# A change to a kernel

A Trainium2 kernel in raw Bass. Each change is traced through the code before it is run; then its result is given, and at the end why.

## The inputs

From the reference program:

~~~python
D_MODEL = 2048
BATCH = 1
SEQ = 256
DEPTH = 1
EPS = 1e-6
NEG_INF = -1e30
FORCE = 1e9
ROPE_THETA = 500000.0
Q_BLOCK = 128
MLA_HEADS = 16
MLA_NOPE = 128
MLA_ROPE = 64
MLA_QK = MLA_NOPE + MLA_ROPE
MLA_V = 128
MLA_Q_RANK = 512
MLA_KV_RANK = 512
NSA_HEADS = 16
NSA_GROUPS = 4
NSA_HPG = NSA_HEADS // NSA_GROUPS
NSA_DK = 192
NSA_DV = 128
NSA_ROPE = NSA_DK // 4
CMP_LEN = 32
CMP_STRIDE = 16
CMP_HIDDEN_K = 4 * NSA_DK
CMP_HIDDEN_V = 4 * NSA_DV
SLC_LEN = 64
SLC_TOPK = 16
WINDOW = 512
SLC_Q_CHUNK = 32
N_BRANCHES = 2
D_FF = -(-8 * D_MODEL // (3 * 256)) * 256
IN_SIZES = (
    MLA_Q_RANK, MLA_KV_RANK, MLA_ROPE,
    NSA_HEADS * NSA_DK,
    NSA_GROUPS * NSA_DK, NSA_GROUPS * NSA_DV,
    NSA_GROUPS * NSA_DK, NSA_GROUPS * NSA_DV,
    NSA_GROUPS * NSA_DK, NSA_GROUPS * NSA_DV,
    NSA_HEADS * 3,
    N_BRANCHES * D_MODEL,
)
D_IN = sum(IN_SIZES)
kernel_name = "hybrid_mla_nsa_gated_swiglu"
~~~

The reference program's inputs, by name, type and shape:

~~~text
x: float32 [1, 256, 2048]
attn_norm_g: float32 [1, 2048]
w_in: float32 [1, 2048, 12144]
mla_q_lat_g: float32 [1, 512]
mla_kv_lat_g: float32 [1, 512]
mla_w_uq: float32 [1, 512, 3072]
mla_w_uk: float32 [1, 512, 2048]
mla_w_uv: float32 [1, 512, 2048]
mla_q_norm_g: float32 [1, 192]
mla_k_norm_g: float32 [1, 192]
nsa_q_norm_g: float32 [1, 192]
nsa_k_norm_g: float32 [1, 3, 192]
cmp_pe_k: float32 [1, 32, 192]
cmp_pe_v: float32 [1, 32, 128]
cmp_k_w1: float32 [1, 6144, 768]
cmp_k_b1: float32 [1, 768]
cmp_k_w2: float32 [1, 768, 192]
cmp_k_b2: float32 [1, 192]
cmp_v_w1: float32 [1, 4096, 512]
cmp_v_b1: float32 [1, 512]
cmp_v_w2: float32 [1, 512, 128]
cmp_v_b2: float32 [1, 128]
w_proj_mla: float32 [1, 2048, 2048]
w_proj_nsa: float32 [1, 2048, 2048]
w_out: float32 [1, 2048, 2048]
ffn_norm_g: float32 [1, 2048]
w_ffn_gate: float32 [1, 2048, 5632]
w_ffn_up: float32 [1, 2048, 5632]
w_ffn_down: float32 [1, 5632, 2048]
~~~

## The kernel

This version passes the check below. Parts that the changes do not touch are left out, as marked.

~~~python
from contextlib import ExitStack, nullcontext
import concourse.bass as bass
from concourse import mybir
F32 = mybir.dt.float32
F32R = mybir.dt.float32r
BF16 = mybir.dt.bfloat16
ALU = mybir.AluOpType
ACT = mybir.ActivationFunctionType
AXX = mybir.AxisListType.X
P = 128
D = 2048
SEQ = 256
TT = SEQ // P
KD = D // P
EPS = 1e-6
HEADS, GROUPS = 16, 4
HPG = HEADS // GROUPS
DK, DV = 192, 128
RANK = 512
MLA_NOPE, MLA_ROT, NSA_ROT = 128, 64, 48
CMP_LEN, CMP_STRIDE = 32, 16
NCMP = (SEQ - CMP_LEN) // CMP_STRIDE + 1
CROWS = GROUPS * NCMP
HID_K, HID_V = 4 * DK, 4 * DV
HALF = DK // 2
D_FF = -(-8 * D // (3 * 256)) * 256
KF = D_FF // P
N = 512
# ... lines 29 to 36 stand in the diff
O_VC = O_KC + GROUPS * DK
O_KS = O_VC + GROUPS * DV
# ... lines 39 to 41 left out
O_GN = O_VW + GROUPS * DV
O_GM = O_GN + HEADS * 3
# ... lines 44 to 50 stand in the diff
                 weight=None, col=None, lhs=None, chunk=None, m=None, width=None, rows=None, step=0, start=0,
                 first=False, last=False, off=None, w=None, c0=None, c1=None, h=None):
        self.kind, self.kinds, self.bank, self.which, self.tile, self.pair = kind, kinds, bank, which, tile, pair
        self.slot, self.job, self.lo, self.hi, self.h = slot, job, lo, hi, h
        self.weight, self.col, self.lhs, self.chunk, self.m, self.width, self.rows = weight, col, lhs, chunk, m, width, rows
        self.step, self.start, self.first, self.last = step, start, first, last
        self.off, self.w, self.c0, self.c1 = off, w, c0, c1
        self.base, self.per, self.ahead = {}, {}, None
class Phase:
    def __init__(self, steps, times=1):
        self.steps, self.times = steps, times
# ... lines 62 to 80 left out
def count(s, i, kind, more=0):
    n, per = s.base.get(kind, 0) + more, s.per.get(kind, 0)
    return i * per + n if per else n
def wait(eng, sem, value):
    if isinstance(value, int) and value <= 0:
        return
    eng.wait_ge(sem, value)
# ... lines 88 to 94 left out
def weave(units, extras):
    steps = []
    for k, u in enumerate(units):
        steps.append(u)
        steps += extras.get(k, [])
    for k in sorted(extras):
        if k >= len(units):
            steps += extras[k]
# ... lines 103 to 121 stand in the diff
        if 1 <= k <= njobs:
            st.append(Step("turn_probs", ("turn_probs",), which=which, job=k - 1))
    return extras
def merge_extras(*many):
    out = {}
    for e in many:
        for k, v in e.items():
            out.setdefault(k, []).extend(v)
    return out
def schedule():
    phases = [Phase([Step("setup", ("fill",))] +
                    [Step("turn_x", ("fill", "sfill"), pair=c, bank=c % 4) for c in range(KD // 2)])]
    b = tile_units("A", "w_in", O_KC, "x", KD, N, 2) + [done("A", "kv", off=0, w=N)]
    b += tile_units("B", "w_in", O_KC + N, "x", KD, N, 2) + [done("B", "kv", off=N, w=N)]
    b += tile_units("A", "w_in", O_KC + 2 * N, "x", KD, 256, 4) + [done("A", "kv", off=2 * N, w=256)]
    krg = tile_units("B", "kr_gates", 0, "x", KD, MLA_ROT + 3 * HEADS, 8)
    b += krg + [done("B", "krg")]
    cq = tile_units("A", "w_in", 0, "x", KD, N, 2)
    b += weave(cq, {0: [Step("turn_kc", ("fill",), slot=0)], 1: [Step("turn_kc", ("fill",), slot=1)],
                    2: [Step("turn_kc", ("fill",), slot=2), Step("turn_vc", ("fill",), slot=0)],
                    3: [Step("turn_vc", ("fill",), slot=1), Step("flat", ("flat",), which="v")], 4: [Step("turn_kc", ("fill",), slot=3)],
                    5: [Step("flat", ("flat",), which="k0")], 6: [Step("flat", ("flat",), which="k1")]})
# ... lines 144 to 150 stand in the diff
    c += weave(fk, {0: [done("B", "hidden_v")],
                    20: [Step("turn_hidden", ("fill", "sfill"), c0=6, c1=10)]})
    ckv = tile_units("B", "w_in", RANK, "x", KD, N, 2)
    w2v = tile_units("A", "cmp_v_w2", 0, "hv", HID_V // P, DV, 4)
    w2k = tile_units("A", "cmp_k_w2", 0, "hk", HID_K // P, DK, 3)
# ... lines 156 to 163 stand in the diff
    u = tile_units("A", "mla_w_uk", 0, "ckv", 4, N, 2, step=N)
    u += tile_units("B", "mla_w_uq", 0, "cq", 4, 2 * DK, 2, step=4 * DK)
# ... lines 166 to 202 stand in the diff
        u += tile_units("B", "w_proj_nsa", 0, "on", KD, N, 2, step=N, start=0 if not back else N)
        ex = {7: [done("A", "gate_n")], 15: [Step("done_y_n", ("tileB", "merged"), bank="B", tile=back)]}
# ... lines 205 to 211 left out
    for n in range(NT):
        bank = "AB"[n % 2]
        what, t = ("turn_h", n - 1) if n else ("turn_merged", NT - 1)
        ex = {k + 1: [Step(what, ("fill", "sfill"), pair=k, tile=t)] for k in range(2)}
# ... lines 216 to 218 left out
        u = tile_units("A", "w_ffn_gate", 0, "x", KD, N, 2, step=N, start=N if back else 0)
        u += tile_units("B", "w_ffn_up", 0, "x", KD, N, 2, step=N, start=N if back else 0)
        ex = {7: [Step("done_ff_gate", ("tileA", "ff"), bank="A")], 15: [done("B", "ff_up")]}
# ... lines 222 to 232 left out
        bank = "AB"[n % 2]
        u = tile_units(bank, "w_ffn_down", n * N, "ff", KF, N, 2)
        ex = {2: [Step("turn_ff", ("fill", "sfill"), pair=0, tile=FT - 1)], 3: [Step("turn_ff", ("fill", "sfill"), pair=1, tile=FT - 1)]} if n == 0 else {}
# ... lines 236 to 238 left out
def build(nc, A, out):
    PH = schedule()
    with ExitStack() as ctx:
# ... lines 242 to 244 left out
        def at(name, shape, dt, off):
# ... lines 246 to 251 left out
        def sb(name, shape, dt=F32):
            return at(name, shape, dt, base[0])
# ... lines 254 to 256 left out
        xT_hi = sb("xT_hi", [P, KD, SEQ], F32R)
        xT_lo = sb("xT_lo", [P, KD, SEQ], F32R)
# ... lines 259 to 285 stand in the diff
            return at(name, shape, dt, FIXED + int(kb * KB))
        latT = [[over(f"lat{w}_{p}", [P, 4, SEQ], F32R, 4 * (2 * w + k)) for k, p in enumerate(("hi", "lo"))] for w in range(2)]
        x_sb = over("x_sb", [P, TT, D], F32, 16)
# ... lines 289 to 292 left out
        fv = [over(f"fv_{p}", [P, CMP_LEN, CROWS], F32R, 46 + 7.5 * k) for k, p in enumerate(("hi", "lo"))]
        lat = over("lat", [P, TT, 2, RANK], F32, 61)
        kv = over("kv", [P, TT, 1280], F32, 69)
        kc_turned = over("kc_turned", [HALF, GROUPS, 2, SEQ], F32, 79)
# ... lines 297 to 302 stand in the diff
        hT = [over(f"hT_{p}", [P, 10, CROWS], F32R, 84 + 2.5 * k) for k, p in enumerate(("hi", "lo"))]
        kc = over("kc", [CROWS, DK], F32, 89)
# ... lines 305 to 307 left out
        qk_m = over("qk_m", [P, TT, 8, DK], F32, 64)
        qkT_m = over("qkT_m", [HALF, 8, 2 * SEQ], F32, 76)
        v_m = over("v_m", [P, TT, HPG, DV], F32, 92)
        on = [over(f"on_{p}", [P, HEADS, SEQ], F32R, 64 + 16 * k) for k, p in enumerate(("hi", "lo"))]
        qkT_n = over("qkT_n", [HALF, 6, 2 * SEQ], F32, 0)
        v_n = over("v_n", [P, TT, 2, DV], F32, 12)
        qk_n = over("qk_n", [P, TT, 6, DK], F32, 96)
# ... lines 315 to 320 left out
        ps = [ctx.enter_context(nc.psum_tensor(f"ps{b}", [P, 512], F32)) for b in range(8)]
        BANK = {"A": (ps[0], ps[1]), "B": (ps[2], ps[3])}
        S, TP, OP, QT = ps[4], ps[5], ps[6], ps[7]
        rx, hrx, msx = small[:, 0:2], small[:, 2:4], small[:, 4:6]
        ms, rs = small[:, 8:24], small[:, 24:40]
        mhalf = small[:, 40:56]
        mx, nm, sm, rc = small[:, 56:59], small[:, 59:62], small[:, 62:65], small[:, 65:68]
        hss, rh, rh2 = small[:, 72:80], small[:, 80:82], small[:, 82:84]
# ... lines 329 to 334 stand in the diff
        x_in = [sem(f"x_in{q}") for q in range(NT)]
        xt_in = sem("xt_in")
# ... lines 337 to 339 left out
        free = {"A": sem("freeA"), "B": sem("freeB")}
        filled, fill_hi, fill_out = sem("filled"), sem("fill_hi"), sem("fill_out")
        ms_ready, rstd_ready, scaled, roped = sem("ms_ready"), sem("rstd_ready"), sem("scaled"), sem("roped")
# ... lines 343 to 345 left out
        scored, negmax, exped, probs = sem("scored"), sem("negmax"), sem("exped"), sem("probs_ready")
        turned, pt_out, valued, o_hi, o_free = sem("turned"), sem("pt_out"), sem("valued"), sem("o_hi"), sem("o_free")
# ... lines 348 to 430 left out
        def split_hi(act, s, i, more, rows, n):
            k = slot_of(s, more)
            act.wait_ge(loaded[k], load_count(s, i, more))
            wait(act, used, count(s, i, "unit", more + 1 - RING))
            nc.scalar.activation(whi[0:rows, k, 0:n], raw[0:rows, k, 0:n], ACT.Copy).then_inc(hi_made, 1)
        def split_lo(dve, s, i, more, rows, n):
            k = slot_of(s, more)
            wait(dve, hi_made, count(s, i, "unit", more + 1))
            nc.vector.tensor_tensor(wlo[0:rows, k, 0:n], raw[0:rows, k, 0:n], whi[0:rows, k, 0:n].bitcast(F32),
# ... lines 440 to 447 stand in the diff
                (rows_sb[0:KD, :], A["attn_norm_g"].rearrange("(c p) -> c p", p=P)),
                (rows_sb[KD:2 * KD, :], A["ffn_norm_g"].rearrange("(c p) -> c p", p=P)),
# ... lines 450 to 465 left out
            def copy(dst, src, **kw):
                return nc.scalar.activation(dst, src, ACT.Copy, **kw)
# ... lines 468 to 474 left out
            for s, i in walk(act, PH):
# ... lines 476 to 548 left out
                elif k in ("done_nsa_k", "done_nsa_q"):
                    act.wait_ge(used, count(s, i, "unit"))
                    h0 = 4 if k == "done_nsa_k" else s.h
                    for t in range(TT):
                        ins = copy(qk_n[:, t, h0:h0 + 2, :], BANK[s.bank][t][:, 0:2 * DK].rearrange("p (h n) -> p h n", h=2),
                                   scale=rx[:, t:t + 1])
                    ins.then_inc(free[s.bank], 1)
                elif k == "done_nsa_v":
                    act.wait_ge(used, count(s, i, "unit"))
                    for t in range(TT):
                        ins = copy(v_n[:, t, :, :], BANK[s.bank][t][:, 0:2 * DV].rearrange("p (h n) -> p h n", h=2),
                                   scale=rx[:, t:t + 1])
                    ins.then_inc(free[s.bank], 1)
                elif k == "done_gate_m":
# ... lines 563 to 565 left out
                    ins.then_inc(free[s.bank], 1)
                elif k == "done_gate_n":
                    act.wait_ge(used, count(s, i, "unit"))
# ... lines 569 to 586 stand in the diff
                    if s.which == "mla":
                        copy(pT[:, 0:3 * P], TP[:, 0:3 * P]).then_inc(pt_out, 1)
                    else:
                        copy(pT[:, 0:3 * P], TP[:, 0:3 * P])
                        copy(pT[0:CROWS, 3 * P:4 * P], TP[0:CROWS, 3 * P:4 * P]).then_inc(pt_out, 1)
                elif k == "values":
                    if s.last:
# ... lines 594 to 596 left out
                        copy(o[:, bass.ds(i * HPG + r, 1), :].rearrange("p a n -> p (a n)"), OP[:, 0:SEQ]).then_inc(o_hi, 1)
                elif k == "turn_merged":
                    hi = mT[0]
                    c0 = (i * 4 if s.tile is None else s.tile * 4) + 2 * s.pair
# ... lines 601 to 626 left out
            act.wait_ge(stored, 16 * NT)
        @block.vector
        def _(dve):
            def fence():
                nc.vector.drain()
            def turn_split(s, i, src, hi, lo, gain=None):
                wait(dve, fill_hi, count(s, i, "sfill", 1))
                for c in range(src.shape[1]):
                    if gain is None:
                        ins = nc.vector.tensor_tensor(lo[:, c, :], src[:, c, :], hi[:, c, :].bitcast(F32), ALU.subtract)
                    else:
# ... lines 638 to 653 stand in the diff
            first = True
            for s, i in walk(dve, PH):
# ... lines 656 to 663 left out
                elif k == "setup":
                    dve.wait_ge(filled, 1)
# ... lines 666 to 685 left out
                elif k == "flat":
# ... lines 687 to 702 left out
                    if s.which == "v":
                        hi, lo = fv[0][:], fv[1][:]
                    else:
                        hi, lo = fk[0][:, c::2, :], fk[1][:, c::2, :]
                    nc.vector.tensor_tensor(lo, flat[0:n], hi.bitcast(F32), ALU.subtract).then_inc(flat_out, 1)
                elif k == "lat_a":
# ... lines 709 to 718 stand in the diff
                        ins = nc.vector.scalar_tensor_tensor(out=lat[:, t, s.which, :], in0=lat[:, t, s.which, :], scalar=rs[:, t:t + 1],
                                                             in1=g_lat[:, s.which, :], op0=ALU.mult, op1=ALU.mult)
                    ins.then_inc(scaled, 1)
# ... lines 722 to 724 left out
                elif k in ("done_hidden_k", "done_hidden_v"):
                    kk = k[-1]
                    c0, n = (0, HID_K) if kk == "k" else (HID_K, HID_V)
# ... lines 728 to 739 left out
                    nc.vector.tensor_tensor(a, a, x, ALU.mult).then_inc(made["arg_" + kk], 1)
# ... lines 741 to 743 left out
                    nc.vector.tensor_tensor(x, a, x, ALU.mult).then_inc(made["hidden_" + kk], 1)
                    fence()
                elif k == "turn_hidden":
                    n = s.c1 - s.c0
                    wait(dve, fill_hi, count(s, i, "sfill", 1))
                    nc.vector.tensor_tensor(hT[1][:, s.c0:s.c1, :], QT[:, 0:n * CROWS].rearrange("p (c n) -> p c n", c=n),
                                            hT[0][:, s.c0:s.c1, :].bitcast(F32), ALU.subtract).then_inc(fill_out, 1)
                elif k == "done_cmp_k":
# ... lines 752 to 758 stand in the diff
                    nc.vector.tensor_tensor(v_c[:], BANK[s.bank][0][0:CROWS, 0:DV], b2[:, DK:], ALU.add).then_inc(free[s.bank], 1)
                elif k == "cmp_norm":
# ... lines 761 to 764 left out
                    hw = NSA_ROT // 2
                    x1, x2 = kc[:, 0:hw], kc[:, hw:2 * hw]
                    t = [rot[0:CROWS, 2, 32 * q:32 * q + hw] for q in range(4)]
                    for q, (xx, cs) in enumerate(((x1, cos_c), (x2, sin_c), (x2, cos_c), (x1, sin_c))):
                        nc.vector.tensor_tensor(t[q], xx, cs[:], ALU.mult)
# ... lines 770 to 813 stand in the diff
                    n = 2 if s.which == "mla" else 3
# ... lines 815 to 824 left out
                    nc.vector.tensor_scalar(Pb[:, P:3 * P], Pb[:, P:3 * P], rc[:, 1:2], None, ALU.mult).then_inc(probs, 1)
# ... lines 826 to 846 left out
                elif k == "done_y_n":
# ... lines 848 to 853 left out
                    nc.vector.tensor_tensor(mt[:], mt[:], m, ALU.add).then_inc(made["merged"], 1)
                elif k == "turn_merged":
                    c0 = (i * 4 if s.tile is None else s.tile * 4) + 2 * s.pair
                    turn_split(s, i, FB[s.pair][:, :].rearrange("p (c n) -> p c n", c=2), mT[0][:, bass.ds(c0, 2), :], mT[1][:, bass.ds(c0, 2), :])
                elif k == "done_h":
# ... lines 859 to 863 left out
                    ins.then_inc(free[s.bank], 1)
# ... lines 865 to 871 stand in the diff
                               gcols[:, KD + c0:KD + c0 + 2])
                elif k == "h_norm":
                    nc.vector.tensor_reduce(msh, hss.rearrange("p (t n) -> p t n", t=TT), AXX, ALU.add)
                    fence()
                    nc.vector.tensor_scalar(msh, msh, 1.0 / D, EPS, ALU.mult, ALU.add).then_inc(h_ms, 1)
# ... lines 877 to 879 left out
                    nc.vector.tensor_tensor(hs2, rh, rh2, ALU.mult).then_inc(h_rstd, 1)
# ... lines 881 to 883 left out
                        ins = nc.vector.scalar_tensor_tensor(out=ft[:, t, :], in0=ft[:, t, :], scalar=1.0, in1=BANK["A"][t][:, :],
                                                             op0=ALU.add, op1=ALU.mult)
# ... lines 886 to 890 left out
                        ins = nc.vector.scalar_tensor_tensor(out=ft[:, t, :], in0=ft[:, t, :], scalar=hs2[:, t:t + 1], in1=BANK["B"][t][:, :],
                                                             op0=ALU.mult, op1=ALU.mult)
                    ins.then_inc(free["B"], 1)
                elif k == "turn_ff":
                    c0 = (i * 4 if s.tile is None else s.tile * 4) + 2 * s.pair
                    turn_split(s, i, FB[s.pair][:, :].rearrange("p (c n) -> p c n", c=2), fT[0][:, bass.ds(c0, 2), :], fT[1][:, bass.ds(c0, 2), :])
                elif k == "done_down":
# ... lines 898 to 901 left out
                    ins.then_inc(free[s.bank], 1)
        @block.gpsimd
        def _(pool):
            def fence():
# ... lines 906 to 911 stand in the diff
            rsqrt(rx, msx, TT).then_inc(x_rstd, 1)
            pool.wait_ge(const, 16 * (NCONST - NFIRST))
# ... lines 914 to 920 stand in the diff
                    rsqrt(rs[0:CROWS, 0:1], ms[0:CROWS, 0:1], 1, CROWS).then_inc(cmp_rstd, 1)
# ... lines 922 to 948 stand in the diff
                return nc.tensor.transpose(dst, src, ident[0:rows, 0:rows])
# ... lines 950 to 954 left out
            for s, i in walk(pe, PH):
                k = s.kind
                if k in PAIRED:
                    pe.wait_ge(fill_out, count(s, i, "fill", -1))
                elif "fill" in s.kinds and k not in ("setup", "turn_x"):
                    pe.wait_ge(fill_out, count(s, i, "fill"))
# ... lines 961 to 994 left out
                elif k == "turn_x":
                    pe.wait_ge(x_in[s.pair // 2], 16)
                    pe.wait_ge(fill_out, max(1, count(s, i, "fill") - 3))
                    turn_pair(x_sb, 2 * s.pair * P, FB[s.bank]).then_inc(filled, 1)
                elif k == "turn_kc":
                    pe.wait_ge(free["A"], 2)
                    pe.wait_ge(free["B"], 1)
# ... lines 1002 to 1005 left out
                    ins.then_inc(filled, 1)
# ... lines 1007 to 1013 stand in the diff
                    for c in range(s.c0, s.c1):
                        ins = turn(QT[:, (c - s.c0) * CROWS:(c - s.c0 + 1) * CROWS], hid[:, c * P:(c + 1) * P], CROWS)
                    ins.then_inc(filled, 1)
                elif k == "turn_cmp":
                    pe.wait_ge(cmp_normed, 1)
# ... lines 1019 to 1035 stand in the diff
                    mm(S[:, 0:P], identb[:], maskb[:], start=True, stop=False)
                    mm(S[:, 2 * P:3 * P], identb[:], maskb[:], start=False, stop=False)
# ... lines 1038 to 1046 left out
                        ins = mm(S[:, P:3 * P], q[1], T[:, kk, c * SEQ:(c + 1) * SEQ], start=False, stop=c == 1)
                    ins.then_inc(scored, 1)
# ... lines 1049 to 1054 stand in the diff
                        ins = turn(TP[0:CROWS, 3 * P:4 * P], Pb[:, 3 * P:3 * P + CROWS])
                    ins.then_inc(turned, 1)
                elif k == "values":
                    pe.wait_ge(pt_out, count(s, i, "values", 1))
# ... lines 1059 to 1062 left out
                    if start:
                        pe.wait_ge(o_free, count(s, i, "head", 1))
# ... lines 1065 to 1076 left out
                    pe.wait_ge(free["AB"[s.tile % 2]], count(s, i, "tile" + "AB"[s.tile % 2]))
                    turn_pair(h, s.tile * N + 2 * s.pair * P, FB[s.pair]).then_inc(filled, 1)
                elif k == "turn_ff":
                    pe.wait_ge(free["B"], count(s, i, "tileB"))
# ... lines 1081 to 1122 left out
~~~

## The check

Each version is built for the chip and then run in the instruction-level simulator with its race detector on. The run must end, and the outputs must be finite and agree with the reference within bounds. A version can fail by a data race, a semaphore race, a deadlock, NaN or inf, wrong values, a read of memory that it has not written, or a refusal by the build. The simulator fills memory that was never written with NaN and refuses most reads of bytes that still belong to an earlier tile.

## Change 1, to the kernel above

~~~diff
--- before.py
+++ after.py
@@ -29,8 +29,8 @@
 NT = D // N
 FT = D_FF // N
 SCALE = DK ** -0.5
-MASKED = -1e30
-FLOOR = 1e28
+MASKED = -1e34
+LOWEST = -1e26
 O_KR = 2 * RANK
 O_Q = O_KR + MLA_ROT
 O_KC = O_Q + HEADS * DK
@@ -44,7 +44,7 @@
 D_IN = O_GM + 2 * D
 RING = 4
 SLOT = 1024
-AHEAD = 2
+AHEAD = 3
 NCONST, NFIRST = 22, 5
 class Step:
     def __init__(self, kind, kinds=(), bank=None, which=None, tile=None, pair=None, slot=None, job=None, lo=None, hi=None,
@@ -103,19 +103,24 @@
     return steps
 def done(bank, what, **about):
     return Step("done_" + what, ("tile" + bank,), bank=bank, **about)
-def piece(which, lo, hi, part):
-    kinds = {"a": ("norm_a",), "b": ("norm_b", "rope")}[part]
-    return Step("norm_" + part, kinds, which=which, lo=lo, hi=hi)
-def turn_head(which, slot):
-    return Step("turn_head", ("fill",), which=which, slot=slot)
-def jobs(which, njobs, at):
+def k_sq(which):
+    return Step("k_sq", ("ms",) + ("rope",) * (which == "mla"), which=which)
+def k_scale(which):
+    return Step("k_scale", ("scale",) + ("rope",) * (which == "nsa"), which=which)
+def q_sq(which, h):
+    return Step("q_sq", ("ms", "rope"), which=which, h=h)
+def turn_heads(which, a, b, before=0):
+    return Step("turn_heads", ("fill", "fill"), which=which, lo=a, hi=b, job=before)
+def jobs(which, njobs, at, turns):
     extras = {}
     for k in range(njobs + 2):
         st = extras.setdefault(at[k], [])
         if 1 <= k <= njobs:
             st.append(Step("probs", ("probs",), which=which, job=k - 1))
+        if k in turns:
+            st.insert(0, turn_heads(which, *turns[k], max(0, k - 1)))
         if k < njobs:
-            st.append(Step("scores", ("scores",), which=which, job=k))
+            st.append(Step("scores", ("scores",), which=which, job=k, lo=2 if k in turns else 0))
         if k >= 2:
             last = which == "mla" or (k - 2) % 2 == 1
             st.append(Step("values", ("values",) + ("head",) * last, which=which, job=k - 2, last=last))
@@ -144,7 +149,7 @@
     b += [done("A", "lat", which=0)]
     phases.append(Phase(b))
     fv = tile_units("B", "cmp_v_w1", 0, "fv", CMP_LEN, HID_V, 2)
-    c = weave(fv, {2: [Step("lat_a", ("norm_a",), which=0)], 5: [Step("lat_b", ("norm_b",), which=0)],
+    c = weave(fv, {1: [Step("gains")], 2: [Step("lat_a", ("ms",), which=0)], 5: [Step("lat_b", ("scale",), which=0)],
                    8: [Step("turn_lat", ("fill", "sfill"), which=0, pair=0)], 10: [Step("turn_lat", ("fill", "sfill"), which=0, pair=1)],
                    12: [Step("load_b")]})
     fk = tile_units("A", "cmp_k_w1", 0, "fk", CMP_LEN * 2, HID_K, 1, rows=HALF)
@@ -156,8 +161,8 @@
     c += weave(ckv, {0: [done("A", "hidden_k")], 1: w2v + [done("A", "cmp_v")],
                      4: [Step("turn_hidden", ("fill", "sfill"), c0=0, c1=4)], 5: [Step("turn_hidden", ("fill", "sfill"), c0=4, c1=6)],
                      6: w2k + [done("A", "cmp_k")],
-                     7: [done("B", "lat", which=1), Step("cmp_norm", ("cmp_norm",)), Step("lat_a", ("norm_a",), which=1),
-                         Step("lat_b", ("norm_b",), which=1),
+                     7: [done("B", "lat", which=1), Step("cmp_norm", ("cmp_norm",)), Step("lat_a", ("ms",), which=1),
+                         Step("lat_b", ("scale",), which=1),
                          Step("turn_lat", ("fill", "sfill"), which=1, pair=0), Step("turn_lat", ("fill", "sfill"), which=1, pair=1),
                          Step("turn_cmp", ("fill",))]})
     phases.append(Phase(c))
@@ -166,37 +171,28 @@
     u += tile_units("A", "mla_w_uq", 2 * DK, "cq", 4, 2 * DK, 2, step=4 * DK)
     u += tile_units("B", "mla_w_uv", 0, "ckv", 4, N, 2, step=N)
     u += tile_units("A", "w_in", O_GM, "x", KD, N, 2, step=N)
-    ex = {1: [done("A", "mla_k")],
-          2: [piece("mla", 4, 8, "a")],
-          3: [done("B", "mla_q", h=0)],
-          4: [piece("mla", 4, 8, "b")],
-          5: [done("A", "mla_q", h=2), piece("mla", 0, 2, "a")],
-          7: [done("B", "mla_v"), piece("mla", 0, 2, "b"), piece("mla", 2, 4, "a")],
-          8: [turn_head("mla", 4), piece("mla", 2, 4, "b")],
-          9: [turn_head("mla", 0), turn_head("mla", 5)],
-          10: [turn_head("mla", 1)],
-          11: [turn_head("mla", 6), turn_head("mla", 2)],
-          12: [turn_head("mla", 7)], 13: [turn_head("mla", 3)],
-          16: [done("A", "gate_m")]}
-    phases.append(Phase(weave(u, merge_extras(ex, jobs("mla", HPG, [10, 11, 12, 13, 14, 15]))), GROUPS))
+    ex = {1: [done("A", "mla_k"), k_sq("mla")],
+          2: [k_scale("mla")],
+          3: [done("B", "mla_q", h=0), q_sq("mla", 0)],
+          5: [done("A", "mla_q", h=2), q_sq("mla", 2)],
+          7: [done("B", "mla_v"), turn_heads("mla", HPG, 0)],
+          15: [done("A", "gate_m")]}
+    jb = jobs("mla", HPG, [8, 9, 10, 11, 13, 15], {k: (HPG + k + 1, k + 1) for k in range(HPG - 1)})
+    phases.append(Phase(weave(u, merge_extras(ex, jb)), GROUPS))
     u = tile_units("A", "ks_kw", 0, "x", KD, 2 * DK, 2, step=DK)
     u += tile_units("B", "vs_vw", 0, "x", KD, 2 * DV, 4, step=DV)
     u += tile_units("A", "w_in", O_Q, "x", KD, 2 * DK, 2, step=4 * DK)
     u += tile_units("B", "w_in", O_Q + 2 * DK, "x", KD, 2 * DK, 2, step=4 * DK)
     u += tile_units("A", "w_proj_mla", 0, "om", KD, N, 2, step=N)
-    ex = {7: [done("A", "nsa_k")],
-          8: [piece("nsa", 4, 6, "a")],
-          10: [piece("nsa", 4, 6, "b")],
+    ex = {7: [done("A", "nsa_k"), k_sq("nsa")],
+          9: [k_scale("nsa")],
           11: [done("B", "nsa_v")],
-          16: [turn_head("nsa", 4)], 17: [turn_head("nsa", 5)],
-          19: [done("A", "nsa_q", h=0), piece("nsa", 0, 2, "a")],
-          21: [piece("nsa", 0, 2, "b")],
-          25: [turn_head("nsa", 0)], 26: [turn_head("nsa", 1)],
-          27: [done("B", "nsa_q", h=2), piece("nsa", 2, 4, "a")],
-          28: [piece("nsa", 2, 4, "b")],
-          30: [turn_head("nsa", 2)], 31: [turn_head("nsa", 3)],
-          40: [done("A", "y_m")]}
-    jb = jobs("nsa", 2 * HPG, [27, 28, 29, 30, 31, 32, 33, 34, 35, 35])
+          14: [turn_heads("nsa", 4, 5)],
+          19: [done("A", "nsa_q", h=0), q_sq("nsa", 0)],
+          22: [turn_heads("nsa", 0, 1)],
+          27: [done("B", "nsa_q", h=2), q_sq("nsa", 2)],
+          35: [done("A", "y_m")]}
+    jb = jobs("nsa", 2 * HPG, [23, 24, 26, 28, 30, 31, 32, 33, 34, 35], {4: (2, 3)})
     phases.append(Phase(weave(u, merge_extras(ex, jb)), GROUPS))
     def merged(back):
         u = tile_units("A", "w_in", O_GM + D, "x", KD, N, 2, step=N, start=0 if not back else N)
@@ -259,27 +255,25 @@
         PB_OFF = base[0]
         Pbs = sb("probs", [P, 2, N])
         pT = sb("pT", [P, N])
-        rot = sb("rot", [P, 4, 256])
+        rot = sb("rot", [P, 4, 128])
         ident = sb("ident", [P, P])
         identb = sb("identb", [P, P], BF16)
         maskb = sb("maskb", [P, P], BF16)
         cmaskb = sb("cmaskb", [P, TT, GROUPS, CROWS], BF16)
-        cos_m = sb("cos_m", [P, TT, MLA_ROT // 2])
-        sin_m = sb("sin_m", [P, TT, MLA_ROT // 2])
         cos_n = sb("cos_n", [P, TT, NSA_ROT // 2])
         sin_n = sb("sin_n", [P, TT, NSA_ROT // 2])
         cos_c = sb("cos_c", [CROWS, NSA_ROT // 2])
         sin_c = sb("sin_c", [CROWS, NSA_ROT // 2])
         g_head = sb("g_head", [P, 6, DK])
         gcols = sb("gcols", [P, 2 * KD])
-        peT_k = sb("peT_k", [HALF, 2, CMP_LEN])
-        peT_v = sb("peT_v", [P, CMP_LEN])
         kr = sb("kr", [P, TT, MLA_ROT])
         gates = sb("gates", [P, HEADS, 2, 3])
         kcT = sb("kcT_cmp", [HALF, 2, CROWS])
         v_c = sb("v_c", [CROWS, DV])
-        junk = sb("junk", [P, DK])
-        small = sb("small", [P, 192])
+        junk = sb("junk", [P, 4, DK])
+        rot_m = sb("rot_m", [P, 4, TT, MLA_ROT // 2])
+        rot_n = sb("rot_n", [P, 4, TT, NSA_ROT // 2])
+        small = sb("small", [P, 208])
         FIXED = base[0]
         KB = 1024
         def over(name, shape, dt, kb):
@@ -297,6 +291,10 @@
         vc_turned = over("vc_turned", [P, GROUPS, SEQ], F32, 87)
         flat = over("flat", [P, CMP_LEN, CROWS], F32, 91)
         g_lat = over("g_lat", [P, 2, RANK], F32, 98.5)
+        cos_m = over("cos_m", [P, TT, MLA_ROT // 2], F32, 102.5)
+        sin_m = over("sin_m", [P, TT, MLA_ROT // 2], F32, 102.75)
+        peT_k = over("peT_k", [HALF, 2, CMP_LEN], F32, 103)
+        peT_v = over("peT_v", [P, CMP_LEN], F32, 103.25)
         hid = over("hid", [CROWS, HID_K + HID_V], F32, 69)
         hid_a = over("hid_a", [CROWS, HID_K + HID_V], F32, 74)
         b1 = over("b1", [CROWS, HID_K + HID_V], F32, 79)
@@ -329,6 +327,9 @@
         gsig = small[:, 88:88 + 96]
         msh = small[:, 84:86]
         hs2 = small[:, 86:88]
+        ms_q, rq = ms[:, 8:16], rs[:, 8:16]
+        neg_rq = small[:, 184:200].rearrange("p (r n) -> p r n", n=4)
+        ms_kr = small[:, 200:202]
         const = sem("const")
         const0 = sem("const0")
         bias_in = sem("bias_in")
@@ -440,8 +441,19 @@
                                     ALU.subtract).then_inc(split, 1)
         FB = [QT, TP, S, OP]
         PAIRED = ("turn_merged", "turn_h", "turn_ff")
+        def bank_of_queries(s):
+            return "AB"[(s.h == 0) == (s.which == "mla")]
         def head_view(which):
-            return (qk_m, qkT_m, cos_m, sin_m, MLA_NOPE, MLA_ROT // 2) if which == "mla" else (qk_n, qkT_n, cos_n, sin_n, 0, NSA_ROT // 2)
+            return (qk_m, qkT_m, rot_m, MLA_NOPE, MLA_ROT // 2) if which == "mla" else (qk_n, qkT_n, rot_n, 0, NSA_ROT // 2)
+        def query(s):
+            return s.job if s.which == "mla" else s.job // 2
+        def branches(s):
+            b = [(0, P, 0), (P, 3 * P, 1)]
+            return b + [(3 * P, 3 * P + CROWS, s.job % 2)] if s.which == "nsa" else b
+        def order(s):
+            if s.which == "mla":
+                return (0, 1)
+            return (1, 2, 0) if s.job % 2 else (0, 1, 2)
         @block.scalar
         def _(act):
             consts = (
@@ -569,18 +581,17 @@
                     for t in range(TT):
                         ins = nc.scalar.activation(mt[:, t, :], BANK[s.bank][t][:, :], ACT.Tanh, scale=hrx[:, t:t + 1])
                     ins.then_inc(free[s.bank], 1)
-                elif k == "turn_head":
-                    if s.slot % 2 == 0:
-                        wait(act, filled, count(s, i, "fill", 1))
-                        copy(head_view(s.which)[1][:, s.slot, :], QT[0:HALF, :]).then_inc(fill_out, 1)
+                elif k == "turn_heads":
+                    act.wait_ge(filled, count(s, i, "fill", 1))
+                    copy(head_view(s.which)[1][:, s.lo, :], QT[0:HALF, :]).then_inc(fill_out, 1)
                 elif k == "scores":
                     Pb = Pbs[:, s.job % 2, :]
                     act.wait_ge(negmax, count(s, i, "scores", 1))
-                    nc.scalar.activation(Pb[:, 0:P], S[:, 0:P], ACT.Exp, bias=nm[:, 0:1], scale=SCALE, accum_out=sm[:, 0:1])
-                    ins = nc.scalar.activation(Pb[:, P:3 * P], S[:, P:3 * P], ACT.Exp, bias=nm[:, 1:2], scale=SCALE, accum_out=sm[:, 1:2])
-                    if s.which == "nsa":
-                        ins = nc.scalar.activation(Pb[:, 3 * P:3 * P + CROWS], S[:, 3 * P:3 * P + CROWS], ACT.Exp, bias=nm[:, 2:3],
-                                                   scale=SCALE, accum_out=sm[:, 2:3])
+                    for n, (c0, c1, tile) in enumerate(branches(s)):
+                        m = 2 * query(s) + tile
+                        o = order(s)[n]
+                        ins = nc.scalar.activation(Pb[:, c0:c1], S[:, c0:c1], ACT.Exp, bias=nm[:, o:o + 1], scale=rq[:, m:m + 1],
+                                                   accum_out=sm[:, n:n + 1])
                     ins.then_inc(exped, 1)
                 elif k == "turn_probs":
                     act.wait_ge(turned, count(s, i, "turn_probs", 1))
@@ -638,16 +649,17 @@
                         ins = nc.vector.scalar_tensor_tensor(out=lo[:, c, :], in0=src[:, c, :], scalar=gain[:, c:c + 1],
                                                              in1=hi[:, c, :].bitcast(F32), op0=ALU.mult, op1=ALU.subtract)
                 ins.then_inc(fill_out, 1)
-            def square_sum(x, acc, j=None):
-                j = junk[0:x.shape[0], 0:x.shape[1]] if j is None else j
-                nc.vector.tensor_tensor_reduce(j, x, x, 1.0, 0.0, ALU.mult, ALU.add, acc)
-                fence()
-            nc.vector.memset(junk[:, 0:8], 0.0).then_inc(o_free, 1)
+            def square_sum(x, acc, j):
+                wide = not isinstance(j, int)
+                nc.vector.tensor_tensor_reduce(j if wide else junk[0:x.shape[0], j, 0:x.shape[1]], x, x, 1.0, 0.0, ALU.mult, ALU.add, acc)
+                if wide:
+                    fence()
+            nc.vector.memset(junk[:, 0, 0:8], 0.0).then_inc(o_free, 1)
             fence()
             for q in range(NT):
                 dve.wait_ge(x_in[q], 16)
                 for t in range(TT):
-                    square_sum(x_sb[:, t, q * N:(q + 1) * N], hss[:, t * NT + q:t * NT + q + 1], rot[:, 0:2, :].rearrange("p a n -> p (a n)"))
+                    square_sum(x_sb[:, t, q * N:(q + 1) * N], hss[:, t * NT + q:t * NT + q + 1], rot[:].rearrange("p a n -> p (a n)"))
             nc.vector.tensor_reduce(msx, hss.rearrange("p (t n) -> p t n", t=TT), AXX, ALU.add)
             fence()
             nc.vector.tensor_scalar(msx, msx, 1.0 / D, EPS, ALU.mult, ALU.add).then_inc(ms_x, 1)
@@ -709,10 +721,10 @@
                     b = "AB"[s.which]
                     dve.wait_ge(free[b], count(s, i, "tile" + b))
                     for t in range(TT):
-                        square_sum(lat[:, t, s.which, :], ms[:, t:t + 1], rot[:, 0:2, :].rearrange("p a n -> p (a n)"))
+                        square_sum(lat[:, t, s.which, :], ms[:, t:t + 1], rot[:].rearrange("p a n -> p (a n)"))
                     nc.vector.tensor_scalar(ms[:, 0:2], ms[:, 0:2], 1.0 / RANK, EPS, ALU.mult, ALU.add).then_inc(ms_ready, 1)
                 elif k == "lat_b":
-                    dve.wait_ge(rstd_ready, count(s, i, "norm_a"))
+                    dve.wait_ge(rstd_ready, count(s, i, "ms"))
                     if s.which == 0:
                         dve.wait_ge(const, 16 * (NCONST - NFIRST))
                     for t in range(TT):
@@ -752,7 +764,8 @@
                     dve.wait_ge(used, count(s, i, "unit"))
                     nc.vector.tensor_tensor(kc[:], BANK[s.bank][0][0:CROWS, 0:DK], b2[:, 0:DK], ALU.add).then_inc(free[s.bank], 1)
                     fence()
-                    square_sum(kc[:], ms[0:CROWS, 0:1])
+                    square_sum(kc[:], ms[0:CROWS, 0:1], 0)
+                    fence()
                     nc.vector.tensor_scalar(ms[0:CROWS, 0:1], ms[0:CROWS, 0:1], 1.0 / DK, EPS, ALU.mult, ALU.add).then_inc(made["cmp_k"], 1)
                 elif k == "done_cmp_v":
                     dve.wait_ge(used, count(s, i, "unit"))
@@ -770,44 +783,83 @@
                     fence()
                     nc.vector.tensor_tensor(x1, t[0], t[1], ALU.subtract)
                     nc.vector.tensor_tensor(x2, t[2], t[3], ALU.add).then_inc(cmp_normed, 1)
-                elif k == "norm_a":
+                elif k == "gains":
+                    dve.wait_ge(const, 16 * (NCONST - NFIRST))
+                    def with_query(kg, qg, rotated, plain):
+                        nc.vector.scalar_tensor_tensor(out=g_head[:, kg, plain], in0=g_head[:, kg, plain], scalar=SCALE, in1=g_head[:, qg, plain],
+                                                       op0=ALU.mult, op1=ALU.mult)
+                        nc.vector.tensor_scalar(g_head[:, kg, rotated], g_head[:, kg, rotated], SCALE, None, ALU.mult)
+                    def rotation(table, cos, sin, g, start, hw):
+                        for n, (cs, g0) in enumerate(((cos, start), (sin, start + hw), (cos, start + hw), (sin, start))):
+                            nc.vector.tensor_tensor(table[:, n, :, :], cs[:], g_head[:, g, g0:g0 + hw].unsqueeze(1).to_broadcast([P, TT, hw]), ALU.mult)
+                    with_query(1, 0, slice(MLA_NOPE, DK), slice(0, MLA_NOPE))
+                    for kg in (3, 4, 5):
+                        with_query(kg, 2, slice(0, NSA_ROT), slice(NSA_ROT, DK))
+                    rotation(rot_m, cos_m, sin_m, 0, MLA_NOPE, MLA_ROT // 2)
+                    rotation(rot_n, cos_n, sin_n, 2, 0, NSA_ROT // 2)
+                    fence()
+                    hw = MLA_ROT // 2
+                    for t in range(TT):
+                        square_sum(kr[:, t, :], ms_kr[:, t:t + 1], t)
+                    fence()
+                    nc.vector.tensor_tensor(kr[:], kr[:], g_head[:, 1, MLA_NOPE:DK].unsqueeze(1).to_broadcast([P, TT, MLA_ROT]), ALU.mult)
+                    fence()
+                    x1, x2 = kr[:, :, 0:hw], kr[:, :, hw:2 * hw]
+                    q4 = [junk[:, q, 0:TT * hw].rearrange("p (t n) -> p t n", t=TT) for q in range(4)]
+                    for q, (xx, cs) in enumerate(((x1, cos_m), (x2, sin_m), (x2, cos_m), (x1, sin_m))):
+                        nc.vector.tensor_tensor(q4[q], xx, cs[:], ALU.mult)
+                    fence()
+                    nc.vector.tensor_tensor(x1, q4[0], q4[1], ALU.subtract)
+                    nc.vector.tensor_tensor(x2, q4[2], q4[3], ALU.add)
+                    fence()
+                elif k == "k_sq":
                     X = head_view(s.which)[0]
                     dve.wait_ge(free["A"], count(s, i, "tileA"))
-                    dve.wait_ge(free["B"], count(s, i, "tileB"))
-                    if s.which == "mla" and s.lo == HPG:
+                    n, w = (HPG, MLA_NOPE) if s.which == "mla" else (2, DK)
+                    for t in range(TT):
+                        for q in range(n):
+                            square_sum(X[:, t, 4 + q, 0:w], ms[:, t * n + q:t * n + q + 1], (t * n + q) % 4)
+                        if n == 4 or t == 1:
+                            fence()
+                    if s.which == "mla":
                         for t in range(TT):
-                            nc.vector.tensor_copy(X[:, t, HPG:2 * HPG, MLA_NOPE:DK], kr[:, t, :].unsqueeze(1).to_broadcast([P, HPG, MLA_ROT]))
+                            nc.vector.tensor_scalar(ms[:, t * n:t * n + n], ms[:, t * n:t * n + n], ms_kr[:, t:t + 1], None, ALU.add)
                         fence()
-                    n = s.hi - s.lo
+                    nc.vector.tensor_scalar(ms[:, 0:TT * n], ms[:, 0:TT * n], 1.0 / DK, EPS, ALU.mult, ALU.add).then_inc(ms_ready, 1)
+                elif k == "k_scale":
+                    X = head_view(s.which)[0]
+                    n, w = (HPG, MLA_NOPE) if s.which == "mla" else (2, DK)
+                    dve.wait_ge(rstd_ready, count(s, i, "ms"))
                     for t in range(TT):
                         for q in range(n):
-                            square_sum(X[:, t, s.lo + q, :], ms[:, t * n + q:t * n + q + 1])
-                    nc.vector.tensor_scalar(ms[:, 0:TT * n], ms[:, 0:TT * n], 1.0 / DK, EPS, ALU.mult, ALU.add).then_inc(ms_ready, 1)
-                elif k == "norm_b":
-                    X = head_view(s.which)[0]
-                    n = s.hi - s.lo
-                    dve.wait_ge(rstd_ready, count(s, i, "norm_a"))
-                    for t in range(TT):
-                        for q in range(n):
-                            g = {"mla": 0 if s.lo < 4 else 1, "nsa": 2 if s.lo < 4 else 4 + q}[s.which]
-                            x = X[:, t, s.lo + q, :]
-                            ins = nc.vector.scalar_tensor_tensor(out=x, in0=x, scalar=rs[:, t * n + q:t * n + q + 1], in1=g_head[:, g, :],
+                            x = X[:, t, 4 + q, 0:w]
+                            ins = nc.vector.scalar_tensor_tensor(out=x, in0=x, scalar=rs[:, t * n + q:t * n + q + 1],
+                                                                 in1=g_head[:, 1 if s.which == "mla" else 4 + q, 0:w],
                                                                  op0=ALU.mult, op1=ALU.mult)
                     ins.then_inc(scaled, 1)
-                elif k == "turn_head":
-                    if s.slot % 2 == 1:
-                        wait(dve, filled, count(s, i, "fill", 1))
-                        nc.vector.tensor_copy(head_view(s.which)[1][:, s.slot, :], QT[0:HALF, :]).then_inc(fill_out, 1)
+                elif k == "q_sq":
+                    X = head_view(s.which)[0]
+                    b = bank_of_queries(s)
+                    dve.wait_ge(free[b], count(s, i, "tile" + b))
+                    m = ms_q[:, 2 * s.h:2 * s.h + 4]
+                    for q in range(2):
+                        for t in range(TT):
+                            square_sum(X[:, t, s.h + q, :], m[:, 2 * q + t:2 * q + t + 1], 2 * q + t)
+                    fence()
+                    nc.vector.tensor_scalar(m, m, 1.0 / DK, EPS, ALU.mult, ALU.add).then_inc(ms_ready, 1)
+                elif k == "turn_heads":
+                    dve.wait_ge(filled, count(s, i, "fill", 2))
+                    nc.vector.tensor_copy(head_view(s.which)[1][:, s.hi, :], TP[0:HALF, :]).then_inc(fill_out, 1)
                 elif k == "scores":
                     dve.wait_ge(scored, count(s, i, "scores", 1))
-                    nc.vector.tensor_reduce(mx[:, 0:1], S[:, 0:P], AXX, ALU.max)
-                    nc.vector.tensor_reduce(mx[:, 1:2], S[:, P:3 * P], AXX, ALU.max)
-                    n = 2
-                    if s.which == "nsa":
-                        nc.vector.tensor_reduce(mx[:, 2:3], S[:, 3 * P:3 * P + CROWS], AXX, ALU.max)
-                        n = 3
-                    fence()
-                    nc.vector.tensor_scalar(nm[:, 0:n], mx[:, 0:n], -SCALE, FLOOR, ALU.mult, ALU.min).then_inc(negmax, 1)
+                    dve.wait_ge(rstd_ready, count(s, i, "ms"))
+                    br = branches(s)
+                    for (c0, c1, _), o in zip(br, order(s)):
+                        nc.vector.tensor_reduce(mx[:, o:o + 1], S[:, c0:c1], AXX, ALU.max)
+                    fence()
+                    r, start = query(s), s.job % 2 if s.which == "nsa" else 0
+                    nc.vector.scalar_tensor_tensor(out=nm[:, 0:len(br)], in0=mx[:, 0:len(br)], scalar=LOWEST,
+                                                   in1=neg_rq[:, r, start:start + len(br)], op0=ALU.max, op1=ALU.mult).then_inc(negmax, 1)
                 elif k == "probs":
                     Pb = Pbs[:, s.job % 2, :]
                     dve.wait_ge(exped, count(s, i, "probs", 1))
@@ -865,7 +917,7 @@
                     fence()
                     for t in range(TT):
                         square_sum(h[:, t, s.tile * N:(s.tile + 1) * N], hss[:, t * NT + s.tile:t * NT + s.tile + 1],
-                                   rot[:, 0:2, :].rearrange("p a n -> p (a n)"))
+                                   rot[:].rearrange("p a n -> p (a n)"))
                 elif k == "turn_h":
                     c0 = s.tile * 4 + 2 * s.pair
                     turn_split(s, i, FB[s.pair][:, :].rearrange("p (c n) -> p c n", c=2), xT_hi[:, c0:c0 + 2, :], xT_lo[:, c0:c0 + 2, :],
@@ -906,6 +958,18 @@
                 nc.gpsimd.drain()
             def rsqrt(dst, src, n, rows=P):
                 return nc.gpsimd.tensor_tensor(dst, src, mhalf[0:rows, 0:n], ALU.pow)
+            def rotate(X, h0, start, hw, tables, before):
+                x1 = X[:, :, h0:h0 + 2, start:start + hw]
+                x2 = X[:, :, h0:h0 + 2, start + hw:start + 2 * hw]
+                t = [rot[:, q, 0:TT * 2 * hw].rearrange("p (t n h) -> p t n h", t=TT, n=2) for q in range(4)]
+                for q, x in enumerate((x1, x2, x2, x1)):
+                    nc.gpsimd.tensor_tensor(t[q], x, tables[q].unsqueeze(2).to_broadcast([P, TT, 2, hw]), ALU.mult)
+                fence()
+                if before:
+                    before()
+                nc.gpsimd.tensor_tensor(x1, t[0], t[1], ALU.subtract)
+                nc.gpsimd.tensor_tensor(x2, t[2], t[3], ALU.add).then_inc(roped, 1)
+                fence()
             nc.gpsimd.memset(mhalf, -0.5)
             fence()
             pool.wait_ge(ms_x, 1)
@@ -914,7 +978,7 @@
             for s, i in walk(pool, PH):
                 k = s.kind
                 if k == "lat_a":
-                    pool.wait_ge(ms_ready, count(s, i, "norm_a", 1))
+                    pool.wait_ge(ms_ready, count(s, i, "ms", 1))
                     rsqrt(rs[:, 0:TT], ms[:, 0:TT], TT).then_inc(rstd_ready, 1)
                 elif k == "done_cmp_k":
                     pool.wait_ge(made["cmp_k"], 1)
@@ -922,27 +986,32 @@
                 elif k == "h_norm":
                     pool.wait_ge(h_ms, 1)
                     rsqrt(rh, msh, TT).then_inc(h_pow, 1)
-                elif k == "norm_a":
-                    n = TT * (s.hi - s.lo)
-                    pool.wait_ge(ms_ready, count(s, i, "norm_a", 1))
+                elif k == "k_sq":
+                    n = TT * (HPG if s.which == "mla" else 2)
+                    pool.wait_ge(ms_ready, count(s, i, "ms", 1))
                     rsqrt(rs[:, 0:n], ms[:, 0:n], n).then_inc(rstd_ready, 1)
-                elif k == "norm_b":
-                    X, _, cos, sin, start, hw = head_view(s.which)
-                    n = s.hi - s.lo
-                    pool.wait_ge(scaled, count(s, i, "norm_b", 1))
-                    x1 = X[:, :, s.lo:s.hi, start:start + hw]
-                    x2 = X[:, :, s.lo:s.hi, start + hw:start + 2 * hw]
-                    c = cos[:].unsqueeze(2).to_broadcast([P, TT, n, hw])
-                    sn = sin[:].unsqueeze(2).to_broadcast([P, TT, n, hw])
-                    t = [rot[:, q, 0:TT * n * hw].rearrange("p (t n h) -> p t n h", t=TT, n=n) for q in range(4)]
-                    nc.gpsimd.tensor_tensor(t[0], x1, c, ALU.mult)
-                    nc.gpsimd.tensor_tensor(t[1], x2, sn, ALU.mult)
-                    nc.gpsimd.tensor_tensor(t[2], x2, c, ALU.mult)
-                    nc.gpsimd.tensor_tensor(t[3], x1, sn, ALU.mult)
-                    fence()
-                    nc.gpsimd.tensor_tensor(x1, t[0], t[1], ALU.subtract)
-                    nc.gpsimd.tensor_tensor(x2, t[2], t[3], ALU.add).then_inc(roped, 1)
-                    fence()
+                    if s.which == "mla":
+                        fence()
+                        for t in range(TT):
+                            ins = nc.gpsimd.tensor_tensor(qk_m[:, t, HPG:2 * HPG, MLA_NOPE:DK],
+                                                          kr[:, t, :].unsqueeze(1).to_broadcast([P, HPG, MLA_ROT]),
+                                                          rs[:, t * HPG:(t + 1) * HPG].unsqueeze(2).to_broadcast([P, HPG, MLA_ROT]), ALU.mult)
+                        ins.then_inc(roped, 1)
+                elif k == "k_scale" and s.which == "nsa":
+                    pool.wait_ge(scaled, count(s, i, "scale", 1))
+                    rotate(qk_n, 4, 0, NSA_ROT // 2, (cos_n[:], sin_n[:], cos_n[:], sin_n[:]), None)
+                elif k == "q_sq":
+                    X, _, tables, start, hw = head_view(s.which)
+                    b = bank_of_queries(s)
+                    pool.wait_ge(free[b], count(s, i, "tile" + b))
+                    rotate(X, s.h, start, hw, [tables[:, n] for n in range(4)], lambda: pool.wait_ge(ms_ready, count(s, i, "ms", 1)))
+                    q = slice(2 * s.h, 2 * s.h + 4)
+                    rsqrt(rq[:, q], ms_q[:, q], 4)
+                    fence()
+                    r = rq[:, q].rearrange("p (r n) -> p r n", n=2)
+                    for c in (0, 2):
+                        ins = nc.gpsimd.tensor_scalar(neg_rq[:, s.h:s.h + 2, c:c + 2], r, -1.0, None, ALU.mult)
+                    ins.then_inc(rstd_ready, 1)
         @block.tensor
         def _(pe):
             def turn(dst, src, rows=P):
@@ -1007,7 +1076,7 @@
                 elif k == "turn_vc":
                     turn_pair(kv, GROUPS * DK + 2 * s.slot * P, QT).then_inc(filled, 1)
                 elif k == "turn_lat":
-                    pe.wait_ge(scaled, count(s, i, "norm_b"))
+                    pe.wait_ge(scaled, count(s, i, "scale"))
                     turn_pair(lat[:, :, s.which, :], 2 * s.pair * P, QT).then_inc(filled, 1)
                 elif k == "turn_hidden":
                     pe.wait_ge(made["hidden_" + ("k" if s.c0 < 6 else "v")], 1)
@@ -1019,17 +1088,21 @@
                     for c in range(2):
                         ins = turn(QT[0:HALF, c * CROWS:(c + 1) * CROWS], kc[:, c * HALF:(c + 1) * HALF], CROWS)
                     ins.then_inc(filled, 1)
-                elif k == "turn_head":
+                elif k == "turn_heads":
                     X = head_view(s.which)[0]
                     pe.wait_ge(roped, count(s, i, "rope"))
-                    for c in range(2):
-                        for t in range(TT):
-                            ins = turn(QT[0:HALF, c * SEQ + t * P:c * SEQ + (t + 1) * P], X[:, t, s.slot, c * HALF:(c + 1) * HALF])
-                    ins.then_inc(filled, 1)
+                    pe.wait_ge(scaled, count(s, i, "scale"))
+                    if s.job:
+                        pe.wait_ge(pt_out, count(s, i, "turn_probs"))
+                    for slot, bank in ((s.lo, QT), (s.hi, TP)):
+                        for c in range(2):
+                            for t in range(TT):
+                                ins = turn(bank[0:HALF, c * SEQ + t * P:c * SEQ + (t + 1) * P], X[:, t, slot, c * HALF:(c + 1) * HALF])
+                        ins.then_inc(filled, 1)
                 elif k == "scores":
                     T = head_view(s.which)[1]
                     r, kk = (s.job, HPG + s.job) if s.which == "mla" else (s.job // 2, HPG + s.job % 2)
-                    pe.wait_ge(fill_out, count(s, i, "fill"))
+                    pe.wait_ge(fill_out, count(s, i, "fill", -s.lo))
                     wait(pe, exped, count(s, i, "scores"))
                     def mm(dst, l, rr, **kw):
                         return nc.tensor.matmul(dst, l, rr, skip_group_check=True, **kw)
@@ -1049,6 +1122,7 @@
                 elif k == "turn_probs":
                     Pb = Pbs[:, s.job % 2, :]
                     pe.wait_ge(probs, count(s, i, "turn_probs", 1))
+                    pe.wait_ge(fill_out, count(s, i, "fill"))
                     for q in range(3):
                         ins = turn(TP[:, q * P:(q + 1) * P], Pb[:, q * P:(q + 1) * P])
                     if s.which == "nsa":
~~~

### Trace

1. The diff, in order.
- `MASKED` becomes -1e34, `FLOOR` becomes `LOWEST = -1e26`, and `AHEAD` goes from 2 to 3.
- The norm pieces become `k_sq`, `k_scale` and `q_sq`. `turn_heads` turns two slots through QT and TP and counts two fills.
- `jobs` takes `turns` and gives `scores` a `lo` of 2 where a turn sits at the same k. The MLA and NSA positions move.
- `rot` is halved, `cos_m`, `sin_m` and `peT_*` become overlays, `junk` has four rows, and `rot_m`, `rot_n`, `rq`, `neg_rq` and `ms_kr` are new.
- ACT exponentials take `scale=rq`. DVE gains a `gains` step and forms `nm` from `neg_rq`.
- Pool rotates queries. PE waits on `roped`, `scaled`, `pt_out` and `fill_out` differently.

2. Mask constants. A fully masked row has mx = -1e34, and `op0=ALU.max` lifts it to -1e26. Then nm = 1e26·rq, while the exponent input is near -1e34·rq. The largest rq is 1/sqrt(1e-6) = 1000, giving 1e37, which fp32 holds. Exp gives 0, as before. This is finite.

3. Ring. With `AHEAD = 3` and `RING = 4`, if the split at unit u is for unit u+3, `split_hi` waits for used ≥ u+3+1-4 = u. PE reaches that after unit u-1, ahead of unit u in every engine's list. The printed lines show no cycle. The code that assigns `s.ahead` is left out.

4. Small buffers. `ms_q` is ms columns 8..15, while MLA keys use 0..7. `gsig` ends at 184, `neg_rq` is 184..199 and `ms_kr` is 200..201, within 208. `rot` holds TT·2·32 = 128 per row, exactly its width, and cmp_norm reaches 96+24 = 120. These fit.

5. Space. Per-partition growth: junk +2304, rot_m +1024, rot_n +768, small +64. Savings: rot 2048, cos_m and sin_m 512, peT 384. The net is +1216 bytes. The total needs left-out allocations, so no sum can be formed. The new overlays run from 102.5 to 103.375 KiB, after `g_lat` ends at 102.5 and within `qk_n` (96..105), which is written only in the NSA phase.

6. Does `gains` read `kr` before it is written? It waits only for `const`. The writer `done_krg` is in left-out lines. If ACT writes it, that write precedes later `split_hi` instructions in ACT's FIFO, and DVE's `split_lo` waits on `hi_made` for those units before reaching `gains`. If DVE writes it, DVE's own earlier steps are involved. The printed code gives no failure here.

7. Gain algebra. MLA nope keys carry g_k·SCALE·g_q. `kr` carries g_k·SCALE and is rotated. The query tables are cos·g[x1], sin·g[x2], cos·g[x2], sin·g[x1], matching operands (x1, x2, x2, x1). Plain query elements stay raw, since their gain is in the key. The algebra agrees.

8. Does Pool overwrite a query while DVE squares it? `rotate` first reads X into `rot`, then `before()` waits for `ms_ready`, which DVE increments after its squares and fence. Only then does it write x1 and x2. Closed by that callback.

9. Maxima. For NSA odd jobs `order` is (1, 2, 0), so mx columns belong to tiles (1, 0, 1). `neg_rq[:, r, 1:4]` over the repeated (0, 1, 0, 1) gives (1, 0, 1). For even jobs (0, 1, 0) matches start 0. `m = 2 * query(s) + tile` agrees with the layout 2·h+2q+t. Scores wait for `rstd_ready`, and both rq and neg_rq are complete by it.

10. TP sharing. `turn_heads` writes TP after `pt_out` when `s.job` is nonzero. For job 0 the last `values` already waited for `pt_out`. In the other direction, `turn_probs` waits for all of `fill_out`, including DVE's TP copy. Both directions close.

11. MLA scores. The new wait is `pe.wait_ge(fill_out, count(s, i, "fill", -s.lo))`. Turns are {0:(5,1), 1:(6,2), 2:(7,3)}, and (4,0) is turned at position 7. Job 0 reads slots 0 and 4: skipping the last two fills leaves (4,0) covered. Job 1 reads 1 and 5, turned at k=0 and covered. Job 2 reads 2 and 6, turned at k=1 and covered. Job 3 has `lo=0` and waits for all. Here the turned pair serves the next job, so subtracting 2 is sound.

12. NSA scores, same line. The turns are `{4: (2, 3)}`. For k=4, `st.insert(0, turn_heads("nsa", 2, 3, 3))` comes first and then `Step("scores", ..., job=4, lo=2)`. PE selects `r, kk = (s.job // 2, HPG + s.job % 2)`, which is slot 2 and slot 4. Is slot 2 of `qkT_n` ready? Suppose F fills precede this turn. PE's `turn_heads` waits for F, and its transposes raise `filled` twice. ACT copies QT into slot 2 and raises `fill_out`; DVE copies TP into slot 3 and raises it again, so both are done at F+2. Scores job 4 waits for count F+2-2 = F, already true before the turn began.

13. Can another wait close that gap? `wait(pe, exped, count(s, i, "scores"))` requires the exponentials of job 3, at position 28. ACT's slot 2 copy is at position 30, after those exponentials, so that semaphore says nothing about it. The mask matmuls need no copy. Job 3's `probs` is not a PE step, and PE's `turn_probs`, which does wait for all fills, is appended after `scores` for this k. The left-out stretch inside scores prepares the operands and loops the matmuls; the printed waits do not order the copy with them.

14. Consequence. PE reads `qkT_n[:, 2, :]` while ACT may be writing the same slot from QT. Only ACT's `fill_out` increment signals that copy, and PE does not wait for it before job 4. In the first group slot 2 still holds older latent-overlay bytes; later it holds the prior group's query. The other jobs are safe: jobs 0 to 3 use slots 0 and 1, turned at 22 with `lo=0`, and jobs 5 to 7 wait for all fills.

15. Weighing. The arithmetic, Pool rotation, TP reuse and MLA pipeline hold. The one fault is the MLA wait offset carried to NSA job 4, where the pair just turned is needed at once. The missing order exists in every group, so the race detector should report it before stale values can be compared at the output. The forecast is a data race on `qkT_n` slot 2 between the ACT copy and the PE matmuls.

Verdict before the run: it fails with a data race (chance of passing: 5 in 100).

### Result

The version failed with a data race.

~~~text
RaceCondition: Single-core race (core 0)
WRITE(rot_56) without proper synchronization with prior op READ(rot_56) which is DVE instruction #244, but this WRITE is only synchronized with DVE instructions through #243.
Prior Instruction I-4271 : DVE TensorTensor out=[dt.float32@kc_102_set:[[192, 60], [1, 24]]] in=[dt.float32@rot_56_set+256:[[512, 60], [1, 24]], dt.float32@rot_56_set+288:[[512, 60], [1, 24]]] op=AluOpType.subtract 
Current Instruction I-4274 : DVE TENSOR_TENSOR_REDUCE wait:S[freeB]>=4 out=[dt.float32@rot_56_set:[[512, 128], [1, 512]], dt.float32@small_74_set+8:[[208, 128], [1, 1]]] in=[dt.float32@lat_87_set+512:[[2048, 128], [1, 512]], dt.float32@lat_87_set+512:[[2048, 128], [1, 512]], 0, 1] isa_opcode=174 verify=True op_name=TENSOR_TENSOR_REDUCE rd1_en=True subdim=0 shape=CustomDveShape.TTSS imm2=0.0 row=1 perf_max=0 stateful=False 
~~~

## Trying a fix

The message sets DVE read I-4271 (#244) against DVE write I-4274; only instructions through #243 are ordered before the write. I-4271 is the `cmp_norm` subtract, reading `rot` at 256 and 288. I-4274 is the `lat_a` square for `which=1`, writing `rot` elements 0..511. The schedule puts these steps side by side. The old `rot` rows held 256 elements, so scratch row 2 began at 512, beyond the two rows squared. `rot = sb("rot", [P, 4, 128])` moved row 2 to 256, inside the square. The wait on `freeB` does not order the subtract. The final add reads 320 and 352, with the same gap. A drain after that add covers both reads and keeps the smaller buffer. Step 12 already found a separate fault: NSA job 4's short fill wait. It is mended by limiting `lo=2` to MLA.

~~~diff
--- before.py
+++ after.py
@@ -121,5 +121,5 @@
             st.insert(0, turn_heads(which, *turns[k], max(0, k - 1)))
         if k < njobs:
-            st.append(Step("scores", ("scores",), which=which, job=k, lo=2 if k in turns else 0))
+            st.append(Step("scores", ("scores",), which=which, job=k, lo=2 if which == "mla" and k in turns else 0))
         if k >= 2:
             last = which == "mla" or (k - 2) % 2 == 1
@@ -784,4 +784,5 @@
                     nc.vector.tensor_tensor(x1, t[0], t[1], ALU.subtract)
                     nc.vector.tensor_tensor(x2, t[2], t[3], ALU.add).then_inc(cmp_normed, 1)
+                    fence()
                 elif k == "gains":
                     dve.wait_ge(const, 16 * (NCONST - NFIRST))
~~~

The drain finishes both `cmp_norm` reads before `lat_a` writes `rot`; other wide squares already end in a fence. NSA job 4 now waits for F+2, so both copies of its turn land first. ACT and DVE reach those copies before job 4's scores, so no cycle arises. Neither edit changes a count or the space. The remaining risk is a fault in the MLA or NSA phases, which the stopped run may not have reached, or in left-out lines. Chance of passing: 77 in 100.

The patched version passed the check.

The pass confirms that the drain closes the reported fault: DVE's reads of `rot` now finish before the next square writes it. The `lo` hunk was not run alone, so the slot 2 fault stays unproven. It gives up an overlap: job 4's scores now wait for the slot 3 copy too, which they do not read. By the printed lines, turning that pair at k = 3 would also order it. The patched version was not run on a chip.

## Why change 1 failed

The rule comes from the message: to the race detector, a DVE write after a DVE read of overlapping bytes needs explicit ordering. Before the change no fence was needed there, because the squared rows and the scratch row were disjoint. On the chip side, the Trainium skill's VectorE page describes a pipe flush between instructions and measures stale reads after writes; harm from this write after a read was not tried.

The trace in hindsight. The predicted kind was right but by a wrong cause. Steps 12 to 14 decided it, on `qkT_n` slot 2; the message names `rot`. Step 4 recomputed widths ("These fit") but never compared the start of row 2 with the range of the new `rot[:]`. Step 15 is false in "The one fault": the missing order on `rot` is another, and the one reported. The slot 2 fault stands on the printed waits (F+2-2 = F) and is likely real, though no run reported it, and step 13 leans on left-out lines inside `scores`. The patched version does not have it, since its job 4 waits for all fills. Steps 3 and 6 rested on left-out lines; the patched version keeps `AHEAD = 3` and the place of `gains`, so its pass supports both.

To carry over. When a scratch buffer shrinks and a slice of it becomes the whole, recompute the element range of every other user of that buffer, and check that any two uses whose ranges now overlap, at least one of them a write, are ordered: by a drain or a wait on the same engine, by a semaphore across engines.
